# A change to a kernel

A Trainium2 kernel in raw Bass. Each change is traced through the code before it is run; then its result is given, and at the end why.

## The inputs

From the reference program:

~~~python
D_MODEL = 1024
BATCH = 1
SEQ = 256
DEPTH = 2
GRID_W = 64
CTX_LEN = 256
N_EVEN = (DEPTH + 1) // 2
N_ODD = DEPTH // 2
EPS = 1e-6
ROPE_HEAD_DIM = 64
ROPE_FREQS = ROPE_HEAD_DIM // 4
ROPE_BASE = 10000.0
SC_WIDTH = D_MODEL // 2
DA_HEADS = 4
DA_HEAD_DIM = ROPE_HEAD_DIM
DA_V_DIM = 2 * DA_HEAD_DIM
DA_QK_WIDTH = DA_HEADS * 2 * DA_HEAD_DIM
DA_WIDTH = DA_HEADS * DA_V_DIM
Q_BLOCK = 128
EVEN_SPLITS = (SC_WIDTH, 2 * SC_WIDTH, 3 * SC_WIDTH, 3 * SC_WIDTH + DA_QK_WIDTH, 3 * SC_WIDTH + 2 * DA_QK_WIDTH)
EVEN_IN = 3 * SC_WIDTH + 2 * DA_QK_WIDTH + DA_WIDTH
EVEN_OUT = SC_WIDTH + DA_WIDTH
POOL_WINDOWS = (2, 4, 8, 16)
POOL_RADII = tuple(w // 2 for w in POOL_WINDOWS)
POOL_GROUPS = 4
POOL_WIDTH = D_MODEL // 2
POOL_GROUP_DIM = POOL_WIDTH // POOL_GROUPS
RET_HEADS = 4
RET_QK_DIM = ROPE_HEAD_DIM
RET_V_DIM = 2 * RET_QK_DIM
RET_QK_WIDTH = RET_HEADS * RET_QK_DIM
RET_WIDTH = RET_HEADS * RET_V_DIM
RET_CHUNK = 128
ODD_OUT = POOL_WIDTH + RET_WIDTH
TOP_K = 4
def setup_inputs(seed=0):
    out = dict(first_inputs(seed))
    for name, value in second_inputs(seed + 1).items():
        if name != "x":
            out[name + "_2"] = value
    return out
def setup_inputs(seed=0):
    import zlib
    import numpy as np
    out = dict(_drawn_inputs(seed))
    spreads = {}
    factors = {'da_q_norm': 5.52,
     'da_k_norm': 4.811,
     'da_lq1': 7.666,
     'da_lk1': 8.0,
     'da_lq2': 6.449,
     'da_lk2': 8.0,
     'da_subln_g': 2.728,
     'pool_scale': 3.641,
     'ret_gn_g': 6.269,
     'ffn_conv_b': 8.0,
     'g_post_mix_2': 2.937,
     'attn_norm_w_2': 2.945,
     'hgrn_lb_2': 3.703,
     'hgrn_norm_w_2': 6.402,
     'g_post_ffn_2': 4.393,
     'b_router_2': 4.231,
     'b_gu_2': 8.0,
     'b_down_2': 8.0}
    for name, (base, spread) in spreads.items():
        noise = np.random.default_rng([zlib.crc32(name.encode()), seed]).standard_normal(out[name].shape)
        drawn = base * np.exp(spread * noise) if base else spread * noise
        out[name] = __import__('jax').numpy.asarray(drawn.astype(out[name].dtype))
    for name, factor in factors.items():
        out[name] = (out[name] * factor).astype(out[name].dtype)
    return out
~~~

## The kernel

This version passes the check below. Parts that the changes do not touch are left out, as marked.

~~~python
from contextlib import ExitStack
import numpy as np
import concourse.bass as bass
from concourse import mybir
ALU = mybir.AluOpType
ACT = mybir.ActivationFunctionType
AX = mybir.AxisListType
F32 = mybir.dt.float32
I32 = mybir.dt.int32
P = 128
D = 1024
DC = D // P
S = 256
T2 = 512
# ... lines 15 to 18 left out
NE = 32
CAP = 64
MAXB = S * 4 // CAP + NE
RING = 12
NARROW = 7
# ... lines 24 to 33 left out
TAB = [("ones", 256), ("eps", 1), ("ident", 128), ("bd64", 128), ("rot", 128), ("cos", 256), ("sin", 256),
# ... lines 35 to 37 left out
def offsets(spec):
    at, out = 0, {}
    for name, n in spec:
        out[name] = (at, n)
        at += n
    return out, at
VOFF, NV = offsets(VEC)
TOFF, NT = offsets(TAB)
VLATE, TLATE = VOFF["mod_b1"][0], TOFF["tri"][0]
def tables():
    t = {}
    p = np.arange(P)
    t["ident"] = np.eye(P)
# ... lines 51 to 82 left out
def program(nc, xin, vec, tab, late, brouter, mod_w, ev_w_in, ev_w_out, od_w_in, od_w_out, pool_w,
            ffn_w_up, ffn_w_down, w_ada, w_in2, w_out2, w_router, w_gu, w_down, out):
    with ExitStack() as ctx:
        def sb(name, shape, dt=F32):
            return ctx.enter_context(nc.sbuf_tensor(name, shape, dt))
        def sem(name):
            return ctx.enter_context(nc.semaphore(name))
# ... lines 90 to 106 left out
        bank = [ctx.enter_context(nc.psum_tensor(f"bank{i}", [P, 512], F32)) for i in range(8)]
        def V(name, a=0, b=None):
            at, n = VOFF[name]
            return vecs[:, at + a:at + (n if b is None else b)]
        def V1(name, i=0):
            return V(name, i, i + 1)
        def C(name, a=0, b=None):
            at, n = TOFF[name]
            return tabs[:, at + a:at + (n if b is None else b)]
        ident, ones, bd64, rotm = C("ident"), C("ones", 0, P), C("bd64"), C("rot")
# ... lines 117 to 134 left out
        def G(name):
            if name not in names:
                names[name] = sem(name)
            return names[name]
# ... lines 139 to 151 left out
        def full(eng, key):
            b, n = turn[key]
            eng.wait_ge(bank_full[b], n + 1)
            return bank[b]
# ... lines 156 to 210 left out
        XG = big[:, 5, :]
# ... lines 212 to 218 left out
        AV = big[:, 9, :]
        AC = big[:, 10, :]
# ... lines 221 to 224 left out
        OH = big[:, 23, 4 * CAP:6 * CAP].rearrange("p (l s) -> p l s", l=2)
        BG = tmp[:, 1, :]
# ... lines 227 to 257 left out
        def pair_banks(i, half):
            return [bank[4 * (i % 2) + x][:, 0:half] for x in range(4)]
        PAIR_SLOT = {}
# ... lines 261 to 264 left out
        ACC = [at_half[6:8], at_half[3:5], at_half[5:7], at_half[7:8], at_half[8:9], at_half[9:10],
# ... lines 266 to 277 left out
        def _(pe):
            pending = [0]
            def mm(o, l, r, start, stop, inc=None):
                ins = pe.matmul(o, l, r, start=start, stop=stop, skip_group_check=True)
                if inc is not None:
                    ins.then_inc(inc, 1)
# ... lines 284 to 287 left out
            def claim(key, b=None):
# ... lines 289 to 295 left out
                return bank[b], bank_full[b]
# ... lines 297 to 324 left out
            def modulation(m, part):
                w = (mod_w[0], mod_w[1], w_ada[0])[m].rearrange("(p t) n -> p t n", t=8)
                bk, fl = claim(("mr", m, part), 7)
                for s in range(4):
                    ws = slot((w[:, 2 * s:2 * s + 2, D * part:D * part + D], 2048)).rearrange("p (k n) -> p k n", k=2)
                    for k in range(2):
                        t = 2 * s + k
                        for g in range(4):
                            mm(bk[32 * g:32 * g + 32, 0:256], cs[:, t, :], ws[:, k, 256 * g:256 * g + 256],
                               t == 0, t == 7, fl if t == 7 and g == 3 else None)
                    done()
            def reduce(m, part):
                i = SUMMED.index((m, part))
                ws = ACC[i]
# ... lines 339 to 342 left out
                for x, acc in enumerate(ws):
                    last = x == len(ws) - 1
# ... lines 345 to 348 left out
            def turn_rows(m, part):
                freed(pe, ("mr", m, part))
                bk, fl = claim(("mod", m, part), 6 if m == 0 or (m == 1 and part % 2 == 0) else 7)
                for i in range(2):
                    ins = pe.transpose(bk[:, P * i:P * i + P], rows[:, part % 2, P * i:P * i + P], ident)
                ins.then_inc(fl, 1)
            def project(keys, src, n, T, wait=True, first=0, tok0=0):
                ws = slot(src).rearrange("p (k n) -> p k n", k=8)
                for cc, key in enumerate(keys):
                    bk, fl = claim(key)
                    for k in range(DC):
                        if wait:
                            hwait(n, k)
                        mm(bk[:, 0:T], ws[:, k, P * cc:P * cc + P], hT[:, k, tok0:tok0 + T],
                           k == 0, k == DC - 1, fl if k == DC - 1 else None)
                done()
            def project_rows(tag, w, c0, n, tiles, cols=range(2)):
                for s in cols:
                    ws = slot(colsrc(w, c0 + 256 * s)).rearrange("p (k n) -> p k n", k=8)
                    for tt in tiles:
                        bk, fl = claim((tag, s, tt))
                        for k in range(DC):
                            hwait(n, k)
                            mm(bk[:, 0:256], hT[:, k, P * tt:P * tt + P], ws[:, k, :],
                               k == 0, k == DC - 1, fl if k == DC - 1 else None)
                    done()
            def contract(tag, w, srcs, T, waits, behind=None, between=None):
                ng = (len(srcs) + 7) // 8
                for pair in range(4):
                    b2 = [claim((tag, 2 * pair + cc)) for cc in range(2)]
                    for g in range(ng):
                        k0, k1 = 8 * g, min(8 * g + 8, len(srcs))
                        ws = slot(colsrc(w, 256 * pair, 256, k0, k1)).rearrange("p (k n) -> p k n", n=256)
                        for cc in range(2):
                            for k in range(k0, k1):
# ... lines 384 to 386 left out
                                mm(b2[cc][0][:, 0:T], ws[:, k - k0, P * cc:P * cc + P], srcs[k],
# ... lines 388 to 393 left out
            def ffn_seven(l, T):
# ... lines 395 to 400 left out
                def weights(ws, kh, nh):
                    return [ws[:, 4 * kh + k, P * nh:P * nh + P] for k in range(4)]
# ... lines 403 to 448 left out
                PAIR_SLOT["down", l] = len(places)
# ... lines 450 to 522 left out
            def turn_p(u):
# ... lines 524 to 527 left out
                for i in range(nk):
                    ins = pe.transpose(bk[:, P * i:P * i + P], tmp[:, 2 * (u % 2), P * i:P * i + P], ident)
# ... lines 530 to 538 left out
            def fill(u, held):
                ws = held.rearrange("p (k n) -> p k n", k=8)
                if u < 4:
                    bk, fl = claim(("v0", 1, u))
                    for k in range(DC):
                        mm(bk[:, 0:256], hT[:, k, P * u:P * u + P], ws[:, k, :], k == 0, k == DC - 1,
                           fl if k == DC - 1 else None)
                else:
                    part, j = FILL[u]
                    bk, fl = claim(("g", part, j))
                    for k in range(DC):
                        mm(bk[:, :], ws[:, k, P * (j % 2):P * (j % 2) + P], hT[:, k, :], k == 0, k == DC - 1,
# ... lines 551 to 617 left out
            ws = slot((pool_w[0].rearrange("g c d -> c g d"), 512))
            for g in range(4):
                pe.wait_ge(G("pooled"), g + 1)
                bk, fl = claim(("pw", g))
                mm(bk[:, 0:S], ws[:, P * g:P * g + P], RCAT[g], True, True, fl)
# ... lines 623 to 651 left out
            def a_turn(pair):
                for u in pair:
                    pe.wait_ge(G("a_p"), u + 1)
                    bk, fl = claim(("apt", u), 6 + u % 2)
                    for i in range(4):
                        ins = pe.transpose(bk[:, P * i:P * i + P], tmp[:, u % 4, P * i:P * i + P], ident)
                    ins.then_inc(fl, 1)
            def a_pv(pair):
# ... lines 660 to 663 left out
                for i in range(len(hs)):
                    for kt in range(qt + 1):
                        for u, (bk, fl) in zip(pair, bks):
                            h = A2[u][1][i]
                            q0 = 64 * (h % 2)
                            at = P * (i * (qt + 1) + kt)
                            last = i == len(hs) - 1 and kt == qt
                            mm(bk[q0:q0 + 64, P * i:P * i + P], VA[kt][:, 64 * h:64 * h + 64],
                               tmp[:, 4 + u % 2, at:at + P], i == 0 and kt == 0, last, fl if last else None)
            def hgrn_turn(h):
                pe.wait_ge(G("g_ready"), h + 1)
                bk, fl = claim(("kdt", h), 7)
                for tt in range(2):
                    ins = pe.transpose(bk[:, P * tt:P * tt + P], KD[h][:, P * tt:P * tt + P], ident)
# ... lines 678 to 738 left out
            for i in range(4):
                for q in range(4):
                    ins = mm(bk[NE * q:NE * q + NE, P * i:P * i + P], V("bgu")[:, 4 * q + i::16], ident, i == 0, i == 3)
            ins.then_inc(fl, 1)
            bk, fl = claim("bd")
            for i in range(2):
                for r in range(4):
                    ins = mm(bk[NE * r:NE * r + NE, P * i:P * i + P], V("bdn")[:, 2 * r + i::8], ident, i == 0, i == 1)
# ... lines 747 to 752 left out
                hwait(5, k)
                mm(bk[NE * s:NE * s + NE, 0:S], wr[:, k, :], hT[:, k, 0:S], k < 4, k >= 4, fl if k == DC - 1 else None)
            freed(pe, "lp")
            for tt in range(2):
                bk, fl = claim(("lg", tt))
                mm(bk[:, 0:NE], LP[:, P * tt:P * tt + P], C("fold4"), True, False)
                mm(bk[:, 0:NE], ones[0:1, :], brow[0:1, :], False, True, fl)
            def turn_h2(tt):
                for g in range(2):
                    bk, fl = claim(("h2", tt, g), 6 + g)
                    for i in range(4):
                        ins = pe.transpose(bk[:, P * i:P * i + P], hT[:, 4 * g + i, P * tt:P * tt + P], ident)
                    ins.then_inc(fl, 1)
            turn_h2(0)
            turn_rows(2, 5)
            pe.wait_ge(G("mask"), 2)
            for tt in range(2):
                bk, fl = claim(("rank", tt))
                mm(bk[:, 0:NE], C("tri"), msk[:, tt, :], True, tt == 0, fl if tt == 0 else None)
                if tt:
                    mm(bk[:, 0:NE], ones, msk[:, 0, :], False, True, fl)
            bk, fl = claim("count")
            for tt in range(2):
                mm(bk[:, 0:NE], ones, msk[:, tt, :], tt == 0, tt == 1, fl if tt else None)
            turn_h2(1)
            pe.wait_ge(G("diag"), 1)
            bk, fl = claim("tab")
            mm(bk[:, 0:2 * (MAXB + 1)], ones, diag, True, True, fl)
            pe.wait_ge(G("gates"), 1)
            bk, fl = claim("gt")
            for tt in range(2):
                for r in range(4):
                    ins = mm(bk[NE * r:NE * r + NE, P * tt:P * tt + P], gate[:, tt, :], ident, tt == 0, tt == 1)
            ins.then_inc(fl, 1)
            base = len(stream)
            MOE["slot0"] = base
            for s in range(RING):
                place()
            def wslot(s, e):
                i, uses, last = places[base + s]
                pe.wait_ge(w_full[i], e * 16 + 16 * (uses + 1))
                return wring[:, i, :]
            def xmm(o, l, r, start, stop, inc=None):
                ins = pe.matmul(o, l, r, start=start, stop=stop, skip_group_check=True)
                if inc is not None:
                    ins.then_inc(inc, 1)
            def halves(bk, i):
                return bk[CAP * i:CAP * i + CAP, :]
            def kchunk(x, k):
                at = P * (k % 4) + CAP * (k // 4)
                return x[:, at:at + CAP]
            def gather(sels, inc):
                pe.wait_ge(G("m_sel"), sels)
                for tt in range(2):
                    for i in range(2):
                        last = tt == 1 and i == 1
                        xmm(halves(bank[7], i), SEL[:, tt, :], H2[:, tt, T2 * i:T2 * i + T2], tt == 0, tt == 1,
                            G("m_rows") if last else inc if (tt == 0 and i == 0) else None)
            def flip(dst, src, n, inc):
# ... lines 812 to 831 stand in the diff
                    for q in range(4):
                        inc = None
                        if t == 7 and q % 2:
                            inc = G("m_glu") if q == 1 else G("m_lin")
                        elif t < 7 and q == 3:
# ... lines 837 to 845 stand in the diff
                        for i in range(2):
                            last = j == 1 and i == 1
                            xmm(halves(bank[6], i), kchunk(AC, k), ws[:, j, T2 * i:T2 * i + T2], k == 0, k == 7,
                                (G("m_y") if s == 3 else G("moe_used")) if last else None)
            def scatter(inc=None):
                for c4 in range(4):
                    for i in range(2):
                        c = 4 * i + c4
                        xmm(bank[c // 2][:, S * (c % 2):S * (c % 2) + S],
                            YK[CAP * i:CAP * i + CAP, P * c4:P * c4 + P], SGT[CAP * i:CAP * i + CAP, :],
                            False, False, inc if c == 7 else None)
            for b in range(4, 8):
                pe.wait_ge(bank_free[b], turns[b])
            freed(pe, "bg")
            pe.wait_ge(G("tables"), 2)
            gather(1, None)
# ... lines 862 to 872 stand in the diff
            accs = [claim(("acc", r), r)[0] for r in range(4)]
            for i in range(2):
                for r in range(4):
# ... lines 876 to 897 stand in the diff
                pe.wait_ge(G("m_sgt"), b)
# ... lines 899 to 908 stand in the diff
            pe.wait_ge(G("m_sgt"), nblk)
            pe.wait_ge(G("m_yk"), nblk)
            scatter(G("moe_done"))
            pe.wait_ge(G("m_lin_in"), nblk)
            for n, c in enumerate((0, 1, 2, 3, 6, 7, 4, 5)):
                if c < 6:
                    pe.wait_ge(G("fin_sq_act"), c + 1)
                else:
                    pe.wait_ge(G("fin_sq_dve"), 1)
                mm(bank[4][:, 0:S], ones, hT[:, c, 0:S], n == 0, n == DC - 1, G("fin_stat") if n == DC - 1 else None)
        @block.scalar
        def _(act):
            chain = [0]
            def link(ins):
                chain[0] += 1
                ins.then_inc(G("act_chain"), 1)
                act.wait_ge(G("act_chain"), chain[0])
            def A(o, i, f, **kw):
                return act.activation(o, i, f, **kw)
            def rstd(key, o, n, width):
                bk = full(act, key)
                r = A(o, bk[:, 0:width], ACT.Ln, scale=1.0 / n, bias=C("eps"))
                release(r, key)
                freed(act, key)
                return A(o, o, ACT.Exp, scale=-0.5)
            def logs():
                act.preload_act_table_set("natural_log_exp_and_others")
            def norm_root(n, ready):
                m, part, T = NORM[n]
                if n in (0, 2, 4):
                    logs()
                for c in range(DC):
                    ready(c)
                    A(hT[:, c, 0:T], xT[:, c, 0:T], ACT.Square).then_inc(G("x_squared"), 1)
                rstd(("stat", n), tmp[:, 0, 0:T], D, T).then_inc(G("rstd"), 1)
            def norm_affine(n):
                m, part, T = NORM[n]
                act.wait_ge(G("gsc"), n + 1)
                for c in range(DC):
                    act.wait_ge(G("x_scaled"), DC * n + c + 1)
                    for hf in range(T // S):
                        ins = A(hT[:, c, S * hf:S * hf + S], hT[:, c, S * hf:S * hf + S], ACT.Identity,
                                scale=gsc[:, n, c, hf:hf + 1], bias=modv[:, m, 8 * part + c, hf:hf + 1])
                    ins.then_inc(G("h_ready"), 1)
                if n in IN_NORM:
                    take_rows(*IN_NORM[n])
            def norm(n, ready):
                norm_root(n, ready)
                if n == 1:
                    take_rows(0, 5)
                norm_affine(n)
            def ffn_seven(l, T):
                half = T // 2
                for i in range(NPAIR + 1):
                    if i < NPAIR:
                        act.wait_ge(G(f"st_prod{l}"), PRODUCTS[i, "first"])
                        if i >= 2:
                            act.wait_ge(G(f"st_c22{l}"), i - 1)
                        A(PART[i % 2][0][:, 0:half], pair_banks(i, half)[0], ACT.Copy).then_inc(G(f"st_p1{l}"), 1)
                    jj = (i - 1) // 2
                    if i % 2:
                        act.wait_ge(G(f"st_out{l}"), i)
                        act.wait_ge(G(f"st_c11{l}"), i)
                        for c in range(2):
# ... lines 973 to 975 left out
                            A(tmp[:, j % 4, 0:T], COUT[0][:, c, 0:T], ACT.Identity, scale=V1(f"fcw_{l}", FC + j),
                              bias=V1(f"fcb_{l}", j)).then_inc(G(f"ffn_mid{l}"), 1)
                    if i < NPAIR:
# ... lines 979 to 984 left out
                        A(COUT[i % 2][:, 0, 0:half], pair_banks(i, half)[0], ACT.Copy).then_inc(G(f"st_c11{l}"), 1)
# ... lines 986 to 990 left out
            def take_rows(m, part):
# ... lines 992 to 995 left out
                release(A(rows[:, part % 2, :], bk[:, 0:256], ACT.Copy), ("mr", m, part))
# ... lines 997 to 1016 left out
            for c in range(8):
# ... lines 1018 to 1020 left out
                A(big[:, c, :], bk[:, :], ACT.Copy)
# ... lines 1022 to 1027 left out
            def take_v(s, tt):
                bk = full(act, ("v0", s, tt))
                release(A(Vt(tt)[:, 256 * s:256 * s + 256], bk[:, 0:256], ACT.Copy), ("v0", s, tt))
# ... lines 1031 to 1034 left out
            def exps(u):
# ... lines 1036 to 1040 left out
                for m in range(2):
                    bk = full(act, ("s", u, m))
                    release(A(tmp[:, 2 * (u % 2) + m, 0:w], bk[:, 0:w], ACT.Exp, scale=0.125,
                              bias=sm[:, 8 + 8 * (u % 2) + m:9 + 8 * (u % 2) + m],
                              accum_out=sm[:, 10 + 8 * (u % 2) + m:11 + 8 * (u % 2) + m]), ("s", u, m))
            def copy_pt(u):
# ... lines 1047 to 1051 left out
                release(A(tmp[:, 4 + u % 2, 0:w], bk[:, 0:w], ACT.Copy), ("pt", u))
            def copy_o(u):
                h, qt = UNITS[u]
                bk = full(act, ("o", u))
                release(A(Oh(h)[:, P * qt:P * qt + P], bk[:, 0:P], ACT.Copy), ("o", u))
            def copy_c(j):
                bk = full(act, ("g", 1, j))
                release(A(big[:, 20 + j, :], bk[:, :], ACT.Copy), ("g", 1, j))
# ... lines 1060 to 1084 left out
            link(A(sm[:, 24:32], sm[:, 24:32], ACT.Copy, scale=-1.0))
# ... lines 1086 to 1093 left out
            for i in range(2):
                bk = full(act, ("rk", i))
                release(A(RK[i], bk[:, :], ACT.Copy), ("rk", i))
            decay(1)
            for i in range(2):
                bk = full(act, ("rq", i))
                release(A(RQ[i], bk[:, 0:S], ACT.Copy, scale=0.125), ("rq", i))
            decay(2)
            for s in range(2):
                for tt in range(4):
                    bk = full(act, ("v1", s, tt))
                    release(A(RV[tt][:, 256 * s:256 * s + 256], bk[:, 0:256], ACT.Copy), ("v1", s, tt))
# ... lines 1106 to 1110 left out
            for g in range(4):
                bk = full(act, ("rp", g))
                release(A(RCAT[g], bk[:, 0:S], ACT.Copy), ("rp", g))
            for h in range(4):
                bk = full(act, ("ro", h))
                A(RO[h], bk[:, 0:S], ACT.Copy)
# ... lines 1117 to 1136 left out
            def take_projection(key, dst):
                bk = full(act, key)
                release(A(dst, bk[:, 0:S], ACT.Copy), key)
# ... lines 1140 to 1156 left out
            def a_exp(u):
# ... lines 1158 to 1161 left out
                for i in range(len(hs)):
                    ins = A(tmp[:, u % 4, w * i:w * i + w], tmp[:, u % 4, w * i:w * i + w], ACT.Exp,
                            bias=st[:, i:i + 1], accum_out=st[:, 4 + i:5 + i])
                ins.then_inc(G("a_exp"), 1)
            def a_copy(u):
# ... lines 1167 to 1169 left out
                release(A(tmp[:, 4 + u % 2, :], bk[:, :], ACT.Copy), ("apt", u))
            def a_take(u):
# ... lines 1172 to 1175 left out
                A(a2_heads(OA_ALL, u), o, ACT.Copy)
                release(A(a2_heads(hT[:, :, S:T2], u), o, ACT.Square), ("ao", u))
            def copy_kdt(h):
# ... lines 1179 to 1181 left out
                release(A(KDT[h % 2], bk[:, 0:S], ACT.Copy), ("kdt", h))
            def take_or(h):
                bk = full(act, ("or", h))
                A(OR[h], bk[:, 0:S], ACT.Copy)
# ... lines 1186 to 1194 left out
            take_rows2("ir", IR, 0)
            a_take(0)
            a_take(1)
            a_exp(4)
            a_exp(5)
            take_rows2("ir", IR, 1)
            a_copy(2)
            a_copy(3)
            copy_kdt(0)
            a_take(2)
            a_take(3)
            copy_kdt(1)
            a_copy(4)
            a_copy(5)
            take_or(0)
            a_take(4)
            a_take(5)
            copy_kdt(2)
            take_or(1)
            copy_kdt(3)
            for c in range(4):
                rstd(("as2", c), tmp[:, 4 + c // 2, S * (c % 2):S * (c % 2) + S], 64, S).then_inc(G("as_rstd"), 1)
            take_or(2)
            take_or(3)
            for h in range(4):
                rstd(("or2", h), tmp[:, h // 2, S * (h % 2):S * (h % 2) + S], P, S).then_inc(G("or_rstd"), 1)
            act.wait_ge(G("pgain"), 1)
            for c in range(DC):
                bk = full(act, ("wo2", c))
                A(Y2[c], bk[:, 0:S], ACT.Copy, scale=pgain[:, c:c + 1])
                release(A(hT[:, c, 0:S], bk[:, 0:S], ACT.Square), ("wo2", c))
            rstd("post", tmp[:, 0, 0:S], D, S).then_inc(G("post_rstd"), 1)
            take_rows(2, 5)
            bk = full(act, "bg")
            release(A(BG, bk[:, :], ACT.Copy), "bg")
            bk = full(act, "bd")
            release(A(BD, bk[:, 0:S], ACT.Copy), "bd")
            norm(5, lambda c: act.wait_ge(G("x_mixed"), c + 1))
            bk = full(act, "lp")
            release(A(LP, bk[:, 0:S], ACT.Copy), "lp")
            def take_h2(tt):
                for g in range(2):
                    bk = full(act, ("h2", tt, g))
                    release(A(H2[:, tt, T2 * g:T2 * g + T2], bk[:, :], ACT.Copy), ("h2", tt, g))
            take_h2(0)
            for tt in range(2):
                act.wait_ge(G("neg_top"), tt + 1)
                A(rt[:, 32 * tt:32 * tt + 32], lg[:, tt, :], ACT.Exp, bias=sm[:, 104 + tt:105 + tt]).then_inc(G("gate_exp"), 1)
            take_h2(1)
            bk = full(act, "gt")
            release(A(GT, bk[:, 0:S], ACT.Copy), "gt")
            def take_rows_x(n):
                act.wait_ge(G("m_rows"), n)
                A(XS, bank[7][:, :], ACT.Copy).then_inc(G("m_rows_out"), 1)
            def take_columns(n):
                act.wait_ge(G("m_xn"), n - 2)
                act.wait_ge(G("m_lin"), n - 1)
                A(XG, XN, ACT.Copy).then_inc(G("m_xg"), 1)
            def sig(n):
# ... lines 1254 to 1261 stand in the diff
            act.wait_ge(G("tables"), 2)
            nblk = act.value_load(itab[0:1, 2, MAXB:MAXB + 1], min_val=NE, max_val=MAXB - 1)
            take_rows_x(1)
            sig(1)
            take_rows_x(2)
            take_act(1)
            with act.Fori(1, nblk) as b:
                take_g(b)
                sig(b + 1)
                take_columns(b + 2)
                take_act(b + 1)
            take_g(nblk)
            logs()
            act.wait_ge(G("moe_done"), 1)
            for c in range(6):
                A(hT[:, c, 0:S], bank[c // 2][:, S * (c % 2):S * (c % 2) + S], ACT.Square).then_inc(G("fin_sq_act"), 1)
            act.wait_ge(G("fin_stat"), 1)
            link(A(tmp[:, 0, 0:S], bank[4][:, 0:S], ACT.Ln, scale=1.0 / D, bias=C("eps")))
            A(tmp[:, 0, 0:S], tmp[:, 0, 0:S], ACT.Exp, scale=-0.5).then_inc(G("fin_rstd"), 1)
        @block.vector
        def _(dve):
            chain = [0]
            v = dve
            def link(ins):
                chain[0] += 1
                ins.then_inc(G("dve_chain"), 1)
                dve.wait_ge(G("dve_chain"), chain[0])
            def TT(o, a, b, op):
                return v.tensor_tensor(o, a, b, op)
            def TS(o, a, s1, s2, op0, op1=None):
                return v.tensor_scalar(o, a, s1, s2, op0, op1) if op1 is not None else v.tensor_scalar(o, a, s1, None, op0)
            def STT(o, a, s1, b, op0, op1):
                return v.scalar_tensor_tensor(o, a, s1, b, op0, op1)
            MUL, ADD, SUB = ALU.mult, ALU.add, ALU.subtract
            def modulation(m, part):
                w = 2 if m < 2 else 1
                key = ("mod", m, part)
                bk = full(dve, key)
                mv = modv[:, m, 8 * part:8 * part + 8, :].rearrange("p (g i) w -> p g i w", i=2)
                bs = V(f"mod_b{m}", 8 * part, 8 * part + 8).rearrange("p (g i) -> p g i", i=2)
                tr = bk[:, 0:256].rearrange("p (i g w) -> p g i w", i=2, g=4)
                for x in range(w):
                    ins = TT(mv[:, :, :, x], tr[:, :, :, 2 if m == 2 else x], bs, ADD)
                release(ins, key)
                if part % 3 == 1:
                    freed(dve, key)
                    gain = (("n1_0", "n2_0"), ("n1_1", "n2_1"), ("gpm", "gpf"))[m][part // 3]
                    STT(gsc[:, 2 * m + part // 3, :, 0:w], modv[:, m, 8 * part:8 * part + 8, 0:w], 1.0,
                        V(gain).unsqueeze(2).to_broadcast([P, DC, w]), ADD, MUL).then_inc(G("gsc"), 1)
            def norm(n):
                T = NORM[n][2]
                dve.wait_ge(G("rstd"), n + 1)
                for c in range(DC):
                    TT(hT[:, c, 0:T], xT[:, c, 0:T], tmp[:, 0, 0:T], MUL).then_inc(G("x_scaled"), 1)
            def residual(tag, m, part, T):
                for c in range(DC):
                    bk = full(dve, (tag, c))
                    for hf in range(T // S):
                        ins = STT(xT[:, c, S * hf:S * hf + S], bk[:, S * hf:S * hf + S],
                                  modv[:, m, 8 * part + c, hf:hf + 1], xT[:, c, S * hf:S * hf + S], MUL, ADD)
# ... lines 1322 to 1337 left out
            def residual_pair(tag, m, part, pair, T):
                for c in (2 * pair, 2 * pair + 1):
                    bk = full(dve, (tag, c))
                    for hf in range(T // S):
                        ins = STT(xT[:, c, S * hf:S * hf + S], bk[:, S * hf:S * hf + S],
                                  modv[:, m, 8 * part + c, hf:hf + 1], xT[:, c, S * hf:S * hf + S], MUL, ADD)
                    release(ins, (tag, c))
            def weight_sums(l, i):
                at, uses, last = places[PAIR_SLOT[l, i]]
                ws = wring[:, at, :].rearrange("p (k n) -> p k n", k=8)
                b11, b12, b21, b22 = ws[:, 0:4, 0:P], ws[:, 0:4, P:], ws[:, 4:8, 0:P], ws[:, 4:8, P:]
                t1, t2, t3, t4 = (WSUM[i % 2][:, t] for t in range(4))
                dve.wait_ge(w_full[at], 16 * (uses + 1))
# ... lines 1351 to 1483 left out
            def att_p(u):
# ... lines 1485 to 1487 left out
                e0, e1 = tmp[:, 2 * (u % 2), 0:w], tmp[:, 2 * (u % 2) + 1, 0:w]
# ... lines 1489 to 1491 left out
                link(TS(e1, e1, sm[:, o + 5:o + 6], sm[:, 4:5], MUL, MUL))
                STT(e0, e0, sm[:, o + 4:o + 5], e1, MUL, SUB).then_inc(G("att_p"), 1)
# ... lines 1494 to 1706 left out
                bk = full(dve, ("rank", tt))
                release(STT(posn[:, tt, :], bk[:, 0:NE], 1000.0, msk[:, tt, :], ADD, MUL), ("rank", tt))
                freed(dve, ("rank", tt))
                TS(posn[:, tt, :], posn[:, tt, :], -1000.0, None, ADD)
            nb = lr[:, 0, :]
            bk = full(dve, "count")
            link(TS(nb, bk[:, 0:NE], float(CAP), 1.0, ALU.is_gt, ADD))
            for i in range(2, 4):
                ins = STT(nb, bk[:, 0:NE], float(CAP * i), nb, ALU.is_gt, ADD)
                if i == 2:
                    link(ins)
            release(ins, "count")
            freed(dve, "count")
            link(v.tensor_tensor_scan(cum, C("ones", 0, NE), nb, 0.0, MUL, ADD))
            minus_p = C("rbase", 0, 1)
            link(TS(le, cum, minus_p, 0.0, ADD, ALU.is_le))
            link(TT(le2, le, cum, MUL))
            v.tensor_reduce(col[:, 0:1], le, AX.X, ADD)
            link(v.tensor_reduce(col[:, 1:2], le2, AX.X, ALU.max))
            TS(col[:, 0:1], col[:, 0:1], float(NE - 1), None, ALU.min)
            link(TS(col[:, 2:3], col[:, 1:2], minus_p, -float(CAP), ADD, MUL))
            TS(diag[:, 0:MAXB + 1], C("ident", 0, MAXB + 1), col[:, 0:1], None, MUL)
            link(TS(diag[:, MAXB + 1:], C("ident", 0, MAXB + 1), col[:, 2:3], None, MUL))
            TS(sm[:, 126:127], sm[:, 32:33], 1.0, None, MUL).then_inc(G("diag"), 1)
            for tt in range(2):
                TS(IDS[:, tt:tt + 1], minus_p, -1.0, float(P * tt), MUL, ADD)
            TS(itab[:, 1, 0:NE], cum, -1.0, None, ADD)
            link(v.tensor_copy(itab[:, 2, MAXB:MAXB + 1], cum[:, NE - 1:NE]))
            TS(sm[:, 123:124], sm[:, 32:33], 1.0, None, MUL).then_inc(G("tables"), 1)
            for tt in range(2):
                dve.wait_ge(G("gate_exp"), tt + 1)
                link(v.tensor_tensor_reduce(out=gate[:, tt, :], in0=rt[:, 32 * tt:32 * tt + 32], in1=msk[:, tt, :],
                                            scale=1.0, scalar=0.0, op0=MUL, op1=ADD,
                                            accum_out=sm[:, 106 + tt:107 + tt]))
                link(v.reciprocal(sm[:, 108 + tt:109 + tt], sm[:, 106 + tt:107 + tt]))
                link(TS(gate[:, tt, :], gate[:, tt, :], sm[:, 108 + tt:109 + tt], None, MUL))
            TS(sm[:, 125:126], sm[:, 32:33], 1.0, None, MUL).then_inc(G("gates"), 1)
            bk = full(dve, "tab")
            v.tensor_copy(itab[:, 0, :], bk[:, 0:MAXB + 1])
            release(v.tensor_copy(offt, bk[:, MAXB + 1:2 * (MAXB + 1)]), "tab")
            freed(dve, "tab")
            TS(sm[:, 124:125], sm[:, 32:33], 1.0, None, MUL).then_inc(G("tables"), 1)
            def select(e, b):
                for tt in range(2):
                    ins = TS(SEL[:, tt, :], C("iota", 0, CAP), offt[:, bass.ds(b, 1)], posn[:, tt, bass.ds(e, 1)], ADD,
                             ALU.is_equal)
                ins.then_inc(G("m_sel"), 1)
            def one_hot(e):
                one = C("fold").rearrange("p (l e) -> p l e", l=2)[:, :, bass.ds(e, 1)]
                v.tensor_copy(OH, one.to_broadcast([P, 2, CAP])).then_inc(G("m_oh"), 1)
            def gselect(e, b, n):
                for tt in range(2):
                    ins = TS(SGS[:, tt, :], C("iota"), offt[:, bass.ds(b, 1)], posn[:, tt, bass.ds(e, 1)], ADD,
                             ALU.is_equal)
                ins.then_inc(G("m_gs_raw"), 1)
                dve.wait_ge(G("m_gs_raw"), n)
                for tt in range(2):
                    ins = TS(SGS[:, tt, :], SGS[:, tt, :], gate[:, tt, bass.ds(e, 1)], None, MUL)
                ins.then_inc(G("m_gs"), 1)
# ... lines 1766 to 1774 stand in the diff
                dve.wait_ge(G("m_lin_in"), n)
                STT(LI, LI, 1.0, GL, ADD, MUL).then_inc(G("m_prod"), 1)
                dve.wait_ge(G("m_prod"), n)
                dve.wait_ge(G("m_sig"), n)
                TT(AV, LI, SI, MUL).then_inc(G("m_act"), 1)
            def take_ids(n, held):
                dve.wait_ge(G("m_rows"), n + 1)
                if held is not None:
                    dve.wait_ge(G("m_xn"), held)
                v.tensor_copy(ITOK[0:1, :], bank[7][0:1, 0:CAP]).then_inc(G("m_tok"), 1)
            def take_y(n):
                dve.wait_ge(G("m_y"), n)
                v.tensor_copy(YK, bank[6][:, :]).then_inc(G("m_yk"), 1)
            dve.wait_ge(G("tables"), 2)
            nblk = dve.value_load(itab[0:1, 2, MAXB:MAXB + 1], min_val=NE, max_val=MAXB - 1)
            one_hot(0)
            select(0, 0)
            e1 = dve.value_load(itab[0:1, 0, 1:2], min_val=0, max_val=NE - 1)
# ... lines 1793 to 1800 stand in the diff
            take_x(2)
            take_ids(2, None)
            with dve.Fori(1, nblk) as b:
                ep = dve.value_load(itab[0:1, 0, bass.ds(b - 1, 1)], min_val=0, max_val=NE - 1)
                en = dve.value_load(itab[0:1, 0, bass.ds(b + 1, 1)], min_val=0, max_val=NE - 1)
                es = dve.value_load(itab[0:1, 0, bass.ds(b + 2, 1)], min_val=0, max_val=NE - 1)
                take_y(b)
# ... lines 1808 to 1816 stand in the diff
            gselect(el, nblk - 1, nblk)
            take_y(nblk)
            dve.wait_ge(G("moe_done"), 1)
            link(v.tensor_copy(big[:, 19, :], bank[3][:, :]))
            y = big[:, 19, :].rearrange("p (c s) -> p c s", s=S)
            TT(hT[:, 6:8, 0:S], y, y, MUL).then_inc(G("fin_sq_dve"), 1)
            dve.wait_ge(G("fin_rstd"), 1)
            for c in range(DC):
                ins = STT(YF[c], bank[c // 2][:, S * (c % 2):S * (c % 2) + S], fgain[:, c:c + 1], tmp[:, 0, 0:S], MUL, MUL)
                if c < DC - 1:
                    ins.then_inc(G("y_final"), 1)
                else:
                    link(ins)
                    TT(xT[:, c, 0:S], xT[:, c, 0:S], YF[c], ADD).then_inc(G("x_last"), 1)
        @block.gpsimd
        def _(pool):
            source = hT.rearrange("p (i c) t -> p i c t", i=2)
            target = XN.rearrange("p (c i s) -> p i c s", c=4, i=2)
            pool.wait_ge(G("tables"), 2)
            nblk = pool.value_load(itab[0:1, 2, MAXB:MAXB + 1], min_val=NE, max_val=MAXB - 1)
            with pool.Fori(1, nblk) as b:
                pool.wait_ge(G("m_tok"), b)
                pool.wait_ge(G("m_xg"), b + 1)
                pool.tensor_tensor(PACE, IDS[0:1, 0:1], IDS[0:1, 1:2], ALU.add)
                for g in range(CAP // 16):
                    _, toks = nc.values_load_multi_w_load_instructions(
                        ITOK[0:1, 16 * g:16 * g + 16], engines=[pool.engine], min_val=0, max_val=S - 1,
                        skip_runtime_bounds_check_because="each is 0 or the number of one token, below S")
                    for i, t in enumerate(toks):
                        s = 16 * g + i
                        ins = pool.tensor_copy(target[:, :, :, s:s + 1], source[:, :, :, bass.ds(t, 1)])
                ins.then_inc(G("m_xn"), 1)
            for c in range(DC - 1):
                pool.wait_ge(G("y_final"), c + 1)
                pool.tensor_tensor(xT[:, c, 0:S], xT[:, c, 0:S], YF[c], ALU.add).then_inc(G("x_final"), 1)
        @block.sync
        def _(sp):
            sp.dma_start(xT[:, :, :], xin).then_inc(G("x_loaded"), 16)
            n0 = MOE["slot0"]
            def load(n, src, w):
                i = places[n][0]
                sp.dma_start(wring[:, i, 0:w] if len(src.shape) == 2 else
                             wring[:, i, 0:w].rearrange("p (k n) -> p k n", k=src.shape[1]),
                             src).then_inc(w_full[i], 16)
            def wait_free(n):
                i, uses, last = places[n]
                if last >= 0:
                    sp.wait_ge(w_used, min(last + 1, n))
                if last == PAIR_SLOT["back", 0]:
                    for part in range(5):
                        full(sp, ("mr", 1, part))
                if last == PAIR_SLOT["back", 1]:
                    full(sp, ("mr", 2, 1))
                    full(sp, ("mr", 2, 2))
            def load_mod(n):
                m, part = SUMMED[n // 8]
                t = n % 8
                if n == 0:
                    sp.wait_ge(w_used, PAIR_SLOT["free"])
                if n == 8:
# ... lines 1877 to 1885 left out
            at = PAIR_SLOT["down", 0] + NARROW - 1
            beside = {PAIR_SLOT["out"] + NARROW - 1: range(0, 8), at: range(8, 16), at + 1: range(16, 28),
                      at + 2: range(28, 38), at + 3: range(38, 48), PAIR_SLOT["down", 1] + NARROW - 1: range(48, 56),
                      PAIR_SLOT["down", 1] + NARROW: range(56, 64)}
# ... lines 1890 to 1902 left out
            with sp.Fori(1, NE) as e:
                c = sp.value_load(itab[0:1, 1, bass.ds(e - 1, 1)], min_val=0, max_val=MAXB - 2)
                for s in range(RING):
                    sp.wait_ge(G("moe_used"), c * RING + (s + 1))
# ... lines 1907 to 1956 left out
~~~

## The check

Each version is built for the chip and then run in the instruction-level simulator with its race detector on. The run must end, and the outputs must be finite and agree with the reference within bounds. A version can fail by a data race, a semaphore race, a deadlock, NaN or inf, wrong values, a read of memory that it has not written, or a refusal by the build. The simulator fills memory that was never written with NaN and refuses most reads of bytes that still belong to an earlier tile. The race detector takes semaphore waits and drains, with what follows from them, as order. Queue order serves between TensorE's matmuls and transposes, except in the row-tile case below; on another engine it does not order a compute instruction's write after an earlier compute instruction's read, whatever the distance. It also counts as data races, when nothing orders them, two engines on one PSUM bank and 32-partition quadrant, reads included; two matmuls from different row tiles of one tiling mode into one bank and quadrant; and two Pool instructions in which different Q7 cores both read or both write the same 16 partitions, the cores being counted from each operand's start partition. A wait on an engine's compute instruction covers its earlier compute instructions. Most reads of SBUF or PSUM bytes last written under another tensor's name are refused, padding included.

## Change 1, to the kernel above

~~~diff
--- before.py
+++ after.py
@@ -812,20 +812,22 @@
                 for c in range(n):
                     ins = pe.transpose(dst[:, P * c:P * c + P], src[:, P * c:P * c + P], ident)
                 ins.then_inc(inc, 1)
-            def turn_act():
-                for c in range(4):
+            def turn_act(hf):
+                for c in (2 * hf, 2 * hf + 1):
                     at = 256 * (c // 2) + c % 2
-                    ins = pe.transpose(bank[6][:, P * c:P * c + P], AV[:, at:at + 255:2], ident)
-                ins.then_inc(G("m_at"), 1)
+                    ins = pe.transpose(bank[6 + c // 2][:, P * c:P * c + P], AV[:, at:at + 255:2], ident)
+                    if c % 2:
+                        ins.then_inc(G("m_at"), 1)
             def token_ids(sels, inc):
                 pe.wait_ge(G("m_sel"), sels)
                 for tt in range(2):
                     xmm(bank[7][0:1, 0:CAP], IDS[:, tt:tt + 1], SEL[:, tt, :], tt == 0, tt == 1,
                         G("m_rows") if tt else inc)
-            def bias():
+            def bias(n):
+                pe.wait_ge(G("m_oh"), n)
                 for hf, i in ((0, 0), (1, 1), (0, 1), (1, 0)):
                     rows_of = slice(64 * hf, 64 * hf + 64)
-                    xmm(halves(bank[4 + hf], i), OH[rows_of, i, :], BG[rows_of, :], False, False)
+                    xmm(halves(bank[4 + hf], i), OH[rows_of, i, :], BG[rows_of, :], True, False)
             def gate_up(ts, e, first=None):
                 for t in ts:
                     ws = wslot(t, e)
@@ -837,9 +839,11 @@
                             inc = G("moe_used")
                         elif t == 0 and q == 0:
                             inc = first
-                        xmm(halves(bank[4 + q // 2], q % 2), kchunk(XG, t), ws[:, T2 * q:T2 * q + T2], t == 0, t == 7, inc)
-            def down(e, ss=range(4)):
+                        xmm(halves(bank[4 + q // 2], q % 2), kchunk(XG, t), ws[:, T2 * q:T2 * q + T2], False, t == 7, inc)
+            def down(e, n, ss=range(4)):
                 for s in ss:
+                    if s < 2:
+                        pe.wait_ge(G("m_ac"), 2 * n + s - 1)
                     ws = wslot(GUC + s, e).rearrange("p (j n) -> p j n", j=2)
                     for j in range(2):
                         k = 2 * s + j
@@ -862,11 +866,9 @@
             nblk = pe.value_load(itab[0:1, 2, MAXB:MAXB + 1], min_val=NE, max_val=MAXB - 1)
             pe.wait_ge(G("m_rows_out"), 1)
             flip(bank[7], XS, 4, G("m_x"))
-            pe.wait_ge(G("m_oh"), 1)
+            bias(1)
             pe.wait_ge(G("m_xg"), 1)
-            gate_up(range(1), 0)
-            bias()
-            gate_up(range(1, 8), 0)
+            gate_up(range(8), 0)
             gather(2, G("moe_used"))
             freed(pe, "bd")
             freed(pe, "gt")
@@ -876,22 +878,20 @@
                     of = slice(NE * r, NE * r + NE)
                     xmm(accs[r][:, S * i:S * i + S], BD[of, P * i:P * i + P], GT[of, :], i == 0, True)
             pe.wait_ge(G("m_act"), 1)
-            turn_act()
+            turn_act(0)
             pe.wait_ge(G("m_rows_out"), 2)
             flip(bank[7], XS, 4, G("m_x"))
-            pe.wait_ge(G("m_ac"), 1)
-            down(0, range(2))
             pe.wait_ge(G("m_xg"), 2)
+            turn_act(1)
+            pe.wait_ge(G("m_lin_in"), 1)
+            bias(2)
+            down(0, 1, range(2))
             token_ids(3, None)
-            down(0, range(2, 4))
+            down(0, 1, range(2, 4))
             with pe.Fori(1, nblk) as b:
                 e = pe.value_load(itab[0:1, 0, bass.ds(b, 1)], min_val=0, max_val=NE - 1)
-                pe.wait_ge(G("m_oh"), b + 1)
-                pe.wait_ge(G("m_lin_in"), b)
                 pe.wait_ge(G("m_xg"), b + 1)
-                gate_up(range(1), e, G("moe_used"))
-                bias()
-                gate_up(range(1, 2), e)
+                gate_up(range(2), e, G("moe_used"))
                 pe.wait_ge(G("m_gs"), b)
                 flip(bank[7], SGS.rearrange("p t s -> p (t s)"), 2, G("m_gt"))
                 gate_up(range(2, 8), e)
@@ -899,10 +899,12 @@
                 token_ids(b + 3, G("moe_used"))
                 pe.wait_ge(G("m_yk"), b)
                 scatter()
+                pe.wait_ge(G("m_lin_in"), b + 1)
+                bias(b + 2)
                 pe.wait_ge(G("m_act"), b + 1)
-                turn_act()
-                pe.wait_ge(G("m_ac"), b + 1)
-                down(e)
+                turn_act(0)
+                turn_act(1)
+                down(e, b + 1)
             pe.wait_ge(G("m_xg"), nblk + 1)
             pe.wait_ge(G("m_gs"), nblk)
             flip(bank[7], SGS.rearrange("p t s -> p (t s)"), 2, G("m_gt"))
@@ -1254,8 +1256,9 @@
                 act.wait_ge(G("m_glu_in"), n)
                 A(SI, GL, ACT.Sigmoid, scale=1.702).then_inc(G("m_sig"), 1)
             def take_act(n):
-                act.wait_ge(G("m_at"), n)
-                A(AC, bank[6][:, :], ACT.Copy).then_inc(G("m_ac"), 1)
+                for hf in range(2):
+                    act.wait_ge(G("m_at"), 2 * n + hf - 1)
+                    A(AC[:, S * hf:S * hf + S], bank[6 + hf][:, S * hf:S * hf + S], ACT.Copy).then_inc(G("m_ac"), 1)
             def take_g(n):
                 act.wait_ge(G("m_gt"), n)
                 A(SGT, bank[7][:, 0:S], ACT.Copy).then_inc(G("m_sgt"), 1)
@@ -1766,9 +1769,10 @@
             def take_x(n):
                 dve.wait_ge(G("m_x"), n)
                 v.tensor_copy(XG, bank[7][:, :]).then_inc(G("m_xg"), 1)
-            def activate(n):
+            def activate(n, e):
                 dve.wait_ge(G("m_glu"), n)
                 TS(GL, bank[4][:, :], 7.0, None, ALU.min).then_inc(G("m_glu_in"), 1)
+                one_hot(e)
                 dve.wait_ge(G("m_lin"), n)
                 TS(LI, bank[5][:, :], 7.0, -7.0, ALU.min, ALU.max).then_inc(G("m_lin_in"), 1)
                 dve.wait_ge(G("m_glu_in"), n)
@@ -1793,8 +1797,7 @@
             dve.wait_ge(G("m_rows"), 1)
             select(e1, 1)
             take_x(1)
-            activate(1)
-            one_hot(e1)
+            activate(1, e1)
             e2 = dve.value_load(itab[0:1, 0, 2:3], min_val=0, max_val=NE - 1)
             dve.wait_ge(G("m_rows"), 2)
             select(e2, 2)
@@ -1808,9 +1811,8 @@
                 gselect(ep, b - 1, b)
                 dve.wait_ge(G("m_rows"), b + 2)
                 select(es, b + 2)
-                activate(b + 1)
+                activate(b + 1, en)
                 take_ids(b + 2, b)
-                one_hot(en)
             fgain = sm[:, 112:120]
             TT(fgain, V("gqf"), modv[:, 2, 40:48, 0], MUL)
             el = dve.value_load(itab[0:1, 0, bass.ds(nblk - 1, 1)], min_val=0, max_val=NE - 1)
~~~

### Trace

1. The hunks, in order.
- `turn_act(hf)`: two transposes per call. Chunks 0,1 go to `bank[6][:, 0:256]`, chunks 2,3 to `bank[7][:, 256:512]`. `m_at` rises twice per block.
- `bias(n)`: waits `m_oh >= n`; its four matmuls into banks 4/5 now have start=True.
- `gate_up`: start is always False. `down(e, n, ss)` waits `m_ac >= 2n+s-1` for s = 0, 1.
- PE prologue: `bias(1)` comes before `gate_up(range(8))`; `turn_act(0)` comes before the second flip; `m_xg >= 2`, `turn_act(1)`, `m_lin_in >= 1` and `bias(2)` come before `down(0, 1, ...)`.
- PE loop: the top waits on `m_oh` and `m_lin_in` are gone; `m_lin_in >= b+1` and `bias(b+2)` follow `scatter()`; both `turn_act` halves follow.
- ACT `take_act`: two copies, from `bank[6][:, 0:256]` and `bank[7][:, 256:512]`; `m_ac` rises twice.
- DVE: `one_hot(e)` moves inside `activate`, between the GL and LI reads.

2. Counts. Block n leaves `m_at` at 2n-1, then 2n, and `take_act(n)` waits 2n-1, then 2n. `down` s=0 uses k=0,1: `kchunk` columns 0:64 and 128:192, first half, wait 2n-1. s=1 uses k=2,3 at 256 and 384, second half, wait 2n. s=2 uses k=4,5 at 64 and 192; s=3 uses 320 and 448; both are covered by the earlier waits. `m_oh`: `one_hot(0)` gives 1, `activate(n)` gives n+1, and trip b needs b+2 from `activate(b+1, en)`. In the last trip `bias(nblk+1)` is met by `activate(nblk)`. `moe_used` increments are unchanged: `first` still rides t=0, q=0.

3. Does start=True in `bias` wipe a sibling group? Each matmul writes `halves(bank[4+hf], i)`, 64 partitions and all 512 columns. The Trainium skill, "PSUM — Partial Sum Buffer", says a first matmul clears bits only over the bank and the quadrants it writes. The four targets (4, 0:64), (5, 64:128), (4, 64:128), (5, 0:64) are disjoint, and each sets its own bits again. `gate_up` with False then adds. Bank 4 gets bias writes only from rows 0:64 and bank 5 only from rows 64:128, so the 64-row tiles never share a bank. The sum is bias plus products, as before.

4. Is OH overwritten while PE still reads it? `one_hot` in `activate(b+1)` follows `dve.wait_ge(G("m_glu"), n)` with n=b+1. That increment is on a `gate_up` matmul issued after `bias(b+1)`, and a wait on an engine's compute instruction covers its earlier compute instructions. The expert is right too: `en = itab[b+1]` feeds `bias(b+2)`, consumed in trip b+1 with `e = itab[b+1]`. That wait closes it.

5. Banks 4/5 against DVE. `bias(b+2)` follows `m_lin_in >= b+1`, on the LI read of bank 5, which covers the earlier GL read of bank 4 on the same engine. `bias(1)` follows the `bank_free[4..7]` waits and `freed(pe, "bg")`. The stray last `bias(nblk+1)` is overwritten in `bank[4][:, 0:256]` by the `fin_stat` matmul with start at n=0, both TensorE with different tile sizes, in queue order.

6. Prologue, bank 7 PE writes. `turn_act(0)` writes bank 6, released by `bank_free`. The flip after `m_rows_out >= 2` is read by DVE `take_x(2)`. `turn_act(1)` follows `pe.wait_ge(G("m_xg"), 2)`, which is that copy. ACT's read of `bank[7][:, 256:512]` follows `m_at >= 2`. `down` s=1 waits `m_ac >= 2` before `token_ids(3)` writes bank 7, and DVE `take_ids(2, None)` waits `m_rows >= 3`, after that. The prologue is ordered.

7. `down` s=0 writes bank 6 after `m_ac >= 2n-1`, the copy out of bank 6. The second copy is in bank 7, so the overlap uses different banks.

8. Loop, bank 7, trip b=1. PE order: flip of SGS (columns 0:256), `m_sgt >= 1` (ACT `take_g` done), `token_ids(4)` writing `bank[7][0:1, 0:64]` and raising `m_rows` to 4, `scatter`, `m_lin_in >= 2`, `bias(3)`, `m_act >= 2`, `turn_act(0)`, `turn_act(1)`. The last writes `bank[7][:, 256:512]` on all four quadrants. DVE order in trip 1: `activate(2, en)`, ending in `TT(AV, LI, SI, MUL).then_inc(G("m_act"), 1)`, then `take_ids(3, 1)`: wait `m_rows >= 4`, wait `m_xn >= 1`, then `v.tensor_copy(ITOK[0:1, :], bank[7][0:1, 0:CAP])`.

9. Is that DVE read ordered against the transposes into bank 7? PE's waits between `token_ids` and `turn_act(1)` are `m_yk >= 1`, `m_lin_in >= 2`, `m_oh >= 3` and `m_act >= 2`. All are on DVE instructions that precede `take_ids(3, 1)`, so none covers the copy. In the other direction, DVE's waits are `m_rows >= 4`, raised by PE before the transposes, and `m_xn >= 1`, from Pool trip 1. Pool waited `m_tok >= 1` and `m_xg >= 2`, both prologue events. Neither side orders the other. The DVE read at partition 0 and the PE write over partitions 0:128 share bank 7, quadrant 0. The columns are disjoint (0:64 against 256:512), but the check counts two engines on one bank and quadrant as a race. The Trainium skill, "PSUM — Partial Sum Buffer", says the same: a different address in the same bank and quadrant still collides. Both sides are released by the same `m_act` increment. Before the change `turn_act` wrote only bank 6, and bank 7 was next written in the following trip, after `m_xg`, which chains through `take_columns`, `m_xn` and Pool's `m_tok` wait.

10. A second pair: ACT `take_act(2)` reads `bank[7][:, 256:512]` after `m_at >= 4`. Its earlier waits are `m_gt >= 1`, `m_glu_in >= 2`, `m_xn >= 1` and `m_lin >= 2`. None is `m_tok >= 2`, so ACT and DVE reads of bank 7, quadrant 0 are also unordered. Middle trips repeat the pattern: `take_ids(b+2, b)` waits `m_xn >= b`, whose Pool trip waited only `m_tok >= b`, one behind. `nblk >= 32`, so trip 1 always runs.

11. Remaining places. The next trip's flip into bank 7 follows `down`'s `m_ac >= 2(b+1)` wait, so ACT's read is finished. `turn_act(0)` into bank 6 follows `m_yk >= b`. AC is rewritten after `m_at`, which follows the previous `down`. Deadlock: `m_oh >= b+2` needs only `m_glu >= b+1`, raised earlier in the same PE trip, so no cycle forms. Semaphore steps each come from one engine in order. The operands are fp32 transposes into PSUM and ScalarE copies out of it, legal, with no new space.

12. Weighing. The prologue, counts and values hold. The first fault is in loop trip 1: the `turn_act(1)` transposes into bank 7 and DVE's `take_ids(3, 1)` read of bank 7, quadrant 0 have no semaphore path between them on any schedule. ACT's read of the same bank comes second. The forecast is a data race, a PSUM bank conflict on bank 7.

Verdict before the run: it fails with a data race (chance of passing: 4 in 100).

### Result

The version failed with a data race.

~~~text
PsumBankConflict: PSUM bank conflict (core 0): PE WRITE(bank7) and the earlier DVE READ(bank7) both use PSUM bank 7, partitions 0-31, and nothing orders them: the earlier instruction is DVE instruction #1229 and engine PE is only synchronized with DVE instructions through #1228.
Prior Instruction I-8848 : DVE TensorCopy wait:S[m_xn]>=R[DVE_DVE___fori_8719_i_snap_8722] out=[dt.int32@rows_set+448:[[512, 1], [1, 64]]] in=[dt.float32@bank7_set:[[512, 1], [1, 64]]]  update:S[m_tok]++1
Current Instruction I-4661 :  PE Matmult out=[dt.float32@bank7_set+256:[[512, 128], [1, 128]]] in=[dt.float32@tabs_set+257:[[2194, 128], [1, 128]], dt.float32@big_set+4864:[[12288, 128], [2, 128]]] start_tensor_calc=True stop_tensor_calc=True is_transpose=True tile_size=(128, 128) tile_position=(0, 0) 
~~~

## Trying a fix

Step 9 found this fault: the DVE copy into `rows_set` that waits on `m_xn` is `take_ids`, and the PE transpose into `bank7_set+256` is `turn_act(1)`. A repair must make PE wait for that copy's own `m_tok` count, b+1 in trip b; this also orders step 10's ACT read.

~~~diff
--- before.py
+++ after.py
@@ -904,4 +904,5 @@
                 pe.wait_ge(G("m_act"), b + 1)
                 turn_act(0)
+                pe.wait_ge(G("m_tok"), b + 1)
                 turn_act(1)
                 down(e, b + 1)
~~~

The prologue raises `m_tok` to 1 and `take_ids(b + 2, b)` raises it to b+1, so the wait covers exactly that read; ACT reads bank 7 only after the transposes. The new risk is a cycle, but the copy needs only `m_rows` from `token_ids(b + 3)`, issued earlier, and `m_xn >= b`, whose Pool trip needs `m_tok >= b` and `m_xg >= b + 1`, both from before this trip's turn. A hidden second fault remains the smaller risk. Chance of passing: 88 in 100.

The patched version passed the check.

The run confirms that with the `m_tok` wait the check passes; the patched version was not run on a chip. The patch cures the fault and gives up the overlap of `turn_act(1)` with the `ITOK` copy and with Pool's trip b before it. Three forecast phrases are false. "must make PE wait": other repairs exist, such as keeping `turn_act` in bank 6, as before the change. "needs only": the copy also stands behind `activate(b + 1)`. "ACT reads bank 7 only after the transposes": `take_g(b)` reads it earlier in the trip.

## Why change 1 failed

The deciding rule comes from the check: two engines on one PSUM bank and 32-partition quadrant need a semaphore order, even on disjoint columns, and a wait on a compute instruction covers that instruction and earlier compute instructions on that engine, not the next. Before change 1, the next write into bank 7 came in the following trip, behind `m_oh >= b + 2` from a `one_hot` that followed the copy. The Trainium skill, "PSUM — Partial Sum Buffer", states that such an overlap raises a collision error and can corrupt the read, here token ids, so a chip would be harmed whenever the two overlap.

The trace in hindsight. Steps 8 and 9 decided it. Step 9 has two slips. The first: "Both sides are released by the same `m_act` increment." Only TensorE waits on `m_act`; the copy follows that instruction in VectorE's queue and waits on `m_rows >= 4` and `m_xn >= 1`. The second is the claim that before the change `m_xg` ordered the next write into bank 7. Trip b + 1 waits `m_xg >= b + 2`, which leads through `take_columns(b + 2)` and `m_xn >= b` only to Pool's `m_tok >= b`, one short of trip b's copy. The order came from `m_oh >= b + 2` and `m_gs >= b + 1`, both raised by VectorE instructions after that copy. Step 10's ScalarE against VectorE pair was not reported, since the run stopped first; the `m_tok` wait closes it in the patched version. Step 11 has two smaller slips, and neither makes a cycle. `m_oh >= b+2` does not need only `m_glu >= b+1`, since that `one_hot` also stands behind `take_y(b)`, `gselect` and the `m_rows >= b+2` wait in VectorE's queue; these rest on work issued earlier too. "Semaphore steps each come from one engine" holds for `m_at`, `m_ac` and `m_oh`, but `m_xg` is raised by VectorE in `take_x` and then by ScalarE in `take_columns`, whose `m_xn` wait puts its steps after VectorE's. Step 5's `bank_free` and `freed(pe, "bg")` ordering rests on left-out helper bodies. The patched version keeps the start=True `bias` and the moved `one_hot`, which supports steps 3 and 4 in the simulator.

To carry over. When a TensorE write is moved into a PSUM bank that another engine also reads, list every access of another engine to that bank and quadrant, in the same loop trip and in the neighbouring ones, disjoint columns included. For an access that comes earlier, check that a wait before the write reaches, directly or through a chain of waits, the access itself or a later compute instruction or drain on that engine; one that reaches only the instruction before it is not enough.
